# A change to a kernel

A Trainium2 kernel in raw Bass for eight cores. Each change is traced through the code before it is run; then its result is given, and at the end why.

## The inputs

From the reference program:

~~~python
D_MODEL = 1024
BATCH = 1
SEQ = 256
DEPTH = 1
MIX_WIDTH = D_MODEL
ATT_HEADS = 8
ATT_HEAD_DIM = 64
IDX_HEADS = 8
IDX_DIM = 64
TOPK_MAX = 256
RET_HEADS = 4
RET_QK_DIM = 128
RET_V_DIM = 128
ROPE_THETA = 10000.0
Q_BLOCK = 128
RET_CHUNK = 128
PEER_HEADS = 8
PEER_NKEYS = 128
PEER_KEY_DIM = 256
PEER_HALF = PEER_KEY_DIM // 2
PEER_TOPK = 16
N_EXPERTS = PEER_NKEYS * PEER_NKEYS
N_MOD = 6
EPS = 1e-6
IN_SPLITS = (ATT_HEADS * ATT_HEAD_DIM, ATT_HEADS * ATT_HEAD_DIM, ATT_HEADS * ATT_HEAD_DIM,
             IDX_HEADS * IDX_DIM, IDX_DIM, IDX_HEADS,
             RET_HEADS * RET_QK_DIM, RET_HEADS * RET_QK_DIM, RET_HEADS * RET_V_DIM, RET_HEADS * RET_V_DIM)
IN_COLS = (3 * ATT_HEADS * ATT_HEAD_DIM + IDX_HEADS * IDX_DIM + IDX_DIM + IDX_HEADS
           + 2 * RET_HEADS * RET_QK_DIM + 2 * RET_HEADS * RET_V_DIM)
kernel_name = "hymba_dsa_retnet_peer_adaln"
_drawn_inputs = setup_inputs
def setup_inputs(seed: int = 0) -> dict:
    key = jax.random.key(seed)
    ks = jax.random.split(key, 13)
    f = jnp.float32
    d = D_MODEL
    nrm = jax.random.normal
    return {
        "x": nrm(ks[0], (BATCH, SEQ, d), f),
        "c": nrm(ks[1], (BATCH, d), f),
        "w_ada": nrm(ks[2], (DEPTH, d, N_MOD * d), f) * (0.5 * d ** -0.5),
        "b_ada": 0.01 * nrm(ks[3], (DEPTH, N_MOD * d), f),
        "norm_mix_g": 1.0 + 0.01 * nrm(ks[4], (DEPTH, d), f),
        "w_in": nrm(ks[5], (DEPTH, d, IN_COLS), f) * d ** -0.5,
        "w_out": nrm(ks[6], (DEPTH, MIX_WIDTH, d), f) * MIX_WIDTH ** -0.5,
        "norm_ffn_g": 1.0 + 0.01 * nrm(ks[7], (DEPTH, d), f),
        "w_pq": nrm(ks[8], (DEPTH, d, PEER_HEADS * PEER_KEY_DIM), f) * d ** -0.5,
        "sub_keys": nrm(ks[9], (DEPTH, PEER_HEADS, 2, PEER_NKEYS, PEER_HALF), f) * PEER_HALF ** -0.5,
        "u_emb": nrm(ks[10], (DEPTH, N_EXPERTS, d), f) * d ** -0.5,
        "v_emb": nrm(ks[11], (DEPTH, N_EXPERTS, d), f) * PEER_HEADS ** -0.5,
        "norm_final_g": 1.0 + 0.01 * nrm(ks[12], (d,), f),
    }
def setup_inputs(seed=0):
    import zlib
    import numpy as np
    out = dict(_drawn_inputs(seed))
    spreads = {}
    factors = {'b_ada': 4.701, 'norm_mix_g': 8.0, 'norm_ffn_g': 26.604, 'norm_final_g': 33.309}
    for name, (base, spread) in spreads.items():
        noise = np.random.default_rng([zlib.crc32(name.encode()), seed]).standard_normal(out[name].shape)
        drawn = base * np.exp(spread * noise) if base else spread * noise
        out[name] = __import__('jax').numpy.asarray(drawn.astype(out[name].dtype))
    for name, factor in factors.items():
        out[name] = (out[name] * factor).astype(out[name].dtype)
    return out
~~~

## The kernel

This version passes the check below. Parts that the changes do not touch are left out, as marked.

~~~python
from contextlib import ExitStack
import numpy as np
import concourse.bass as bass
from concourse import mybir
F32 = mybir.dt.float32
U32 = mybir.dt.uint32
ALU = mybir.AluOpType
ACT = mybir.ActivationFunctionType
AX_X = mybir.AxisListType.X
CORES = 8
P = 128
D = 1024
KC = D // P
T = 256
TC = T // P
TO = T // CORES
TE = T + TO
G = P // TO
DQ = D // G
ATT_H, ATT_D = 8, 64
RET_H, RET_D = 4, 128
TOPK = min(256, T // 4)
PEER_H, NKEYS, PTOP = 8, 128, 16
QUADS = PEER_H // G
N_EXPERTS = NKEYS * NKEYS
N_MOD = 6
SH_M, SC_M, GT_M, SH_F, SC_F, GT_F = range(N_MOD)
EPS = 1e-6
NEG = -1.0e30
TAKEN = -3.0e38
UNIT = 2048
PITCH = UNIT + 64
RING = 14
LHS_RING = 4
W_IN = ("qi", "ka", "qa", "va", "kr", "qr", "vr", "gr")
ROW_MODS = (GT_M, SC_F, SH_F)
STREAM = (("mod", SC_M), ("mod", SH_M), ("in", "qi"), ("in", "ka"), ("modT", GT_M), ("in", "qa"), ("in", "va"),
          ("in", "kr"), ("modT", SC_F), ("in", "qr"), ("in", "vr"), ("modT", SH_F), ("in", "gr"), ("out", 0), ("pq", 0),
          ("pq", 1), ("gate", GT_F))
UNITS_OF = {"mod": 4, "modT": 4, "in": 2, "out": 4, "pq": 4, "gate": 2}
FIRST_UNIT = {}
USER = []
# ... lines 43 to 46 left out
        USER.append((_pe, sum(u[0] == _pe for u in USER) + 1))
N_UNITS = len(USER)
PE_UNITS = sum(u[0] for u in USER)
N_GATHERS = QUADS * PTOP
TAIL = N_UNITS + N_GATHERS
TAIL_K = KC // 2
EIDS_AT = (0, PTOP // 2, PTOP)
FFN_GAIN_ROW = N_MOD * G
FIN_GAIN_ROW = FFN_GAIN_ROW + G
N_ROWS = FIN_GAIN_ROW + G
OWN = dict(c=(0, 8), half=(8, 10), quarter=(10, 14), row=(14, 15), token_of=(15, 16), token=(16, 17), decay=(17, 18),
           row_of_chunk=(18, 20))
OWN_W = 20
TAB = dict(att=(0, 128), ret=(128, 384))
TAB_W = 384
OWN_TAB = dict(att=(0, 64), ret=(64, 192))
KIWI = ATT_D + ATT_H
def build(nc, own_in, xT, stream, gate_whole, gate_halves, keys_in, rows_in, cols_in, kiwi_in, tables, experts, out):
    with ExitStack() as ctx:
        def sb(name, *dims, dt=F32):
            return ctx.enter_context(nc.sbuf_tensor(name, [P, *dims], dt))
        def sem(name):
            return ctx.enter_context(nc.semaphore(name))
        ring = [sb(f"ring{s}", UNIT) for s in range(RING)]
# ... lines 71 to 73 left out
        ident, same_token = sb("ident", P), sb("same_token", P)
# ... lines 75 to 77 left out
        rows = sb("rows", DQ)
# ... lines 79 to 81 left out
        c_col, c_tmp, c_row = sb("c_col", KC), sb("c_tmp", KC), sb("c_row", D)
# ... lines 83 to 85 left out
        mod = sb("mod", N_MOD, DQ)
        gains = sb("gains", 2, DQ)
        mix_scale, mix_shift = sb("mix_scale", KC), sb("mix_shift", KC)
        x_own = sb("x_own", DQ)
        shared_w = 6400
        shared = sb("shared", shared_w)
        top = [0]
        def part(*dims, again=False):
            if again:
                top[0] = 0
            n = int(np.prod(dims))
            at = top[0]
            top[0] += n
            assert top[0] <= shared_w, top[0]
            v = shared[:, at:at + n]
            if len(dims) == 2:
                v = v.rearrange("p (a b) -> p a b", a=dims[0])
            return v
# ... lines 104 to 113 left out
        gained, out_row = u_prod[:, DQ:2 * DQ], u_prod[:, 2 * DQ:3 * DQ]
# ... lines 115 to 123 left out
        row_max, row_sum = sb("row_max", QUADS), sb("row_sum", QUADS)
        mixT = sb("mixT", KC, TO)
        inner, innerT = sb("inner", T), sb("innerT", TC, P)
        gate, centred, ret, sq_junk = sb("gate", P), sb("centred", P), sb("ret", P), sb("sq_junk", P)
        g_mean, g_var = sb("g_mean", 1), sb("g_var", 1)
        x1, hf, hfT, wide_junk = sb("x1", DQ), sb("hf", DQ), sb("hfT", 2, P), sb("wide_junk", DQ)
        ss, rs, eps = sb("ss", 1), sb("rs", 1), sb("eps", 1)
        val = sb("val", QUADS * 2, PTOP)
        idx, idx_f = sb("idx", QUADS * 2, PTOP, dt=U32), sb("idx_f", QUADS * 2, PTOP)
        cval, cpos, cpos_8 = sb("cval", QUADS, PTOP), sb("cpos", QUADS, PTOP, dt=U32), sb("cpos_8", 8, dt=U32)
        rank, rank_f = sb("rank", QUADS * 2, PTOP, dt=U32), sb("rank_f", QUADS * 2, PTOP)
        pick_key = sb("pick_key", QUADS * 2, PTOP)
        eid = sb("eid", N_GATHERS, dt=U32)
# ... lines 137 to 140 left out
        ps = ctx.enter_context(nc.psum_tensor("ps", [P, 8, 512], F32))
        def owned(name):
            return own[:, OWN[name][0]:OWN[name][1]]
        def tb(name):
            return tab[:, TAB[name][0]:TAB[name][1]]
        def own_tb(name):
            return own_tab[:, OWN_TAB[name][0]:OWN_TAB[name][1]]
        iota = key_at[:, 0:PTOP]
        def unit(n):
            return ring[n % RING]
        def tail_block(k):
            at = k - TAIL_K
            return unit(TAIL + at // 2)[:, D * (at % 2):D * (at % 2) + D]
        def made(part):
            return units_used, USER[FIRST_UNIT[part] + UNITS_OF[part[0]] - 1][1]
        def used(n):
            pe, count = USER[n] if n < N_UNITS else (True, PE_UNITS + n - N_UNITS + 1)
            return units_used if pe else mod_units_used, count
        MEAN, GAINS, C_ROW, X_OWN, OWN_ROWS = 7, 2, (0, 1), 3, 0
        MOD = {SC_M: 6, SH_M: 5, GT_M: 0, SC_F: 1, SH_F: 3, GT_F: 4}
        MODT = {SC_M: 3, SH_M: 4}
        KI_RAW, WI, KI, KIT = 7, 6, 4, 4
        Q = {"qi": 5, "qa": 6, "qr": 6}
        QT = {"qi": 3, "qa": 6, "qr": 6}
        KEYS = (0, 1)
        KT = {"ka": (4, 3), "kr": (5, 4)}
        VALUES = (2, 7)
        INDEX, ISC, LOGITS, PROBT, ATT = 7, 5, 5, 4, 3
        INNER, INNERT, GR, RET, RETT = 3, 4, 5, 6, 4
        MIXED, SUMS, HFT, QRYT, SCORE = 5, 6, 4, 7, 3
        QRY = (2, 6)
        SPREAD, EXPERTS = (0, 1), 5
        own_loaded, x_loaded = sem("own_loaded"), sem("x_loaded")
        counted, ident_ready, token_rows_ready = sem("counted"), sem("ident_ready"), sem("token_rows_ready")
        distance_ready, decay_exp = sem("distance_ready"), sem("decay_exp")
        x_own_ready, x_own_copied = sem("x_own_ready"), sem("x_own_copied")
        own_tab_ready, own_tab_copied = sem("own_tab_ready"), sem("own_tab_copied")
        rows_cleared, rows_loaded, cols_loaded = sem("rows_cleared"), sem("rows_loaded"), sem("cols_loaded")
        kiwi_loaded, tab_loaded = sem("kiwi_loaded"), sem("tab_loaded")
        keys_loaded = sem("keys_loaded")
        slot_loaded = [sem(f"slot_loaded{s}") for s in range(RING)]
        gathered = [sem(f"gathered{s}") for s in range(RING)]
        tail_loaded = [sem(f"tail_loaded{k}") for k in range(TAIL_K, KC)]
        last_loaded = sem("last_loaded")
        units_used, mod_units_used = sem("units_used"), sem("mod_units_used")
        v_chain, s_chain = sem("v_chain"), sem("s_chain")
        c_exp, c_ready, means_ready = sem("c_exp"), sem("c_ready"), sem("mean_w_ready")
        squared, mean_ready, eps_ready, root_ready = (sem("squared"), sem("mean_ready"), sem("eps_ready"),
                                                      sem("root_ready"))
        gains_ready, gains_copied = sem("gains_ready"), sem("gains_copied")
        mod_ready, mod_copied, modT_ready = sem("mod_ready"), sem("mod_copied"), sem("modT_ready")
        gate_ready = sem("gate_ready")
        affine_ready, h_even, h_odd = sem("affine_ready"), sem("h_even"), sem("h_odd")
        ki_raw_ready, ki_raw_copied, c_spread, c_row_copied = (sem("ki_raw_ready"), sem("ki_raw_copied"), sem("c_spread"),
                                                               sem("c_row_copied"))
        mod_col_ready = sem("mod_col_ready")
        ki_ready, ki_rotated, wi_ready, wi_copied = sem("ki_ready"), sem("ki_rotated"), sem("wi_ready"), sem("wi_copied")
        q_rotated = {w: sem(f"{w}_rotated") for w in ("qi", "qa", "qr")}
# ... lines 199 to 213 left out
        x1_squares, x1_sums, x1_root = sem("x1_squares"), sem("x1_sums"), sem("x1_root")
        hf_ready, hfT_ready, hfT_copied = sem("hf_ready"), sem("hfT_ready"), sem("hfT_copied")
        qry_copied, qryT_ready, qryT_copied, score_copied = (sem("qry_copied"), sem("qryT_ready"), sem("qryT_copied"),
                                                             sem("score_copied"))
        scored = sem("scored")
        spread_ready, spread_copied = sem("spread_ready"), sem("spread_copied")
        eid_ready, gate_low, gate_exp = sem("eid_ready"), sem("gate_low"), sem("gate_exp")
        dot_ready, gelu_ready, lhs_ready = sem("dot_ready"), sem("gelu_ready"), sem("lhs_ready")
        x2_squares, x2_sums, x2_root = sem("x2_squares"), sem("x2_sums"), sem("x2_root")
        x2_scale, out_ready, out_scaled, stored = sem("x2_scale"), sem("out_ready"), sem("out_scaled"), sem("stored")
        def gather_landed(e, j):
            e.wait_ge(gathered[j % RING], 16 * (j // RING + 1))
        block = ctx.enter_context(nc.Block())
        @block.sync
        def _(sp):
            sp.dma_start(own[:], own_in).then_inc(own_loaded, 16)
            for n in range(N_UNITS):
                if n >= RING:
                    sp.wait_ge(*used(n - RING))
                if n == FIRST_UNIT["in", "qi"]:
                    sp.dma_start(tab[:], tables).then_inc(tab_loaded, 16)
                sp.dma_start(unit(n)[:], stream[n, :, 0:UNIT]).then_inc(slot_loaded[n % RING], 16)
            sp.wait_ge(out_ready, 1)
            sp.dma_start(out[:, 0:P], out_row[:, 0:P]).then_inc(stored, 16)
            sp.wait_ge(stored, 32)
        @block.gpsimd
        def _(pool):
            pool.iota(key_at[:], [[1, T]], base=0, channel_multiplier=0, allow_small_or_imprecise_dtypes=True
                      ).then_inc(counted, 1)
            pool.iota(token_at[:], [[0, G], [1, TO]], base=0, channel_multiplier=0, allow_small_or_imprecise_dtypes=True
                      ).then_inc(counted, 1)
            pool.memset(rows[:], 0.0).then_inc(rows_cleared, 1)
            pool.dma_start(in_cols[:], cols_in).then_inc(cols_loaded, 16)
            pool.wait_ge(rows_cleared, 1)
            pool.dma_start(rows[0:N_ROWS, :], rows_in).then_inc(rows_loaded, 16)
            pool.dma_start(kiwi[:], kiwi_in).then_inc(kiwi_loaded, 16)
            for j in range(N_GATHERS):
                n = N_UNITS + j
                if j in EIDS_AT:
                    pool.wait_ge(eid_ready, EIDS_AT.index(j) + 1)
                pool.wait_ge(*used(n - RING))
                pool.indirect_dma_start(out=unit(n)[:], out_offset=None, in_=experts,
                                        in_offset=bass.IndirectOffsetOnAxis(ap=eid[:, j:j + 1], axis=0)
                                        ).then_inc(gathered[j % RING], 16)
            for k in range(TAIL_K, KC - 1):
                if k % 2 == 0:
                    pool.wait_ge(*used(TAIL + (k - TAIL_K) // 2 - RING))
                pool.dma_start(tail_block(k), gate_whole[k - TAIL_K]).then_inc(tail_loaded[k - TAIL_K], 16)
            for half, landed in enumerate((tail_loaded[-1], last_loaded)):
                pool.dma_start(tail_block(KC - 1)[:, D // 2 * half:D // 2 * half + D // 2], gate_halves[half]
                               ).then_inc(landed, 16)
        @block.scalar
        def _(e):
            def copy(to, source, done):
                e.activation(to, source, ACT.Copy).then_inc(done, 1)
            e.dma_start(h[:], xT).then_inc(x_loaded, 16)
            e.wait_ge(own_loaded, 16)
            e.activation(c_tmp[:], owned("c"), ACT.Exp, scale=-1.0).then_inc(c_exp, 1)
# ... lines 272 to 276 left out
            for i in range(2):
                half = slice(i * KC // 2, (i + 1) * KC // 2)
                e.activation(squares[:, half, :], h[:, half, :], ACT.Square).then_inc(squared, 1)
            e.wait_ge(x_own_ready, 1)
            copy(x_own[:], ps[:, X_OWN, 0:DQ], x_own_copied)
# ... lines 282 to 298 left out
            copy(kiT[:], ps[:, KIT, 0:T], kiT_copied)
            def copy_keys(w, to):
                for c in range(TC):
                    e.wait_ge(kT_ready[w], c + 1)
                    copy(to[:, :, P * c:P * c + P], ps[:, KT[w][c], :].rearrange("p (g s) -> p g s", g=4), kT_copied[w])
            def copy_values(w, to):
                e.wait_ge(*made(("in", w)))
                for c in range(TC):
                    copy(to[:, c, :], ps[:, VALUES[c], :], v_copied[w])
# ... lines 308 to 323 left out
            e.wait_ge(*made(("in", "gr")))
            e.dma_start(keys, keys_in).then_inc(keys_loaded, 16)
            e.activation(gate[:], ps[:, GR, 0:P], ACT.Exp, scale=-1.0).then_inc(gr_exp, 1)
            e.wait_ge(g_eps, 1)
# ... lines 328 to 333 left out
            e.wait_ge(x1_sums, 1)
            e.activation(rs[:], ps[:, SUMS, 0:1], ACT.Sqrt, bias=eps[:]).then_inc(x1_root, 1)
            e.wait_ge(hfT_ready, 1)
            copy(hfT[:], ps[:, HFT, 0:T].rearrange("p (i t) -> p i t", i=2), hfT_copied)
# ... lines 338 to 340 left out
            for q in range(QUADS):
# ... lines 342 to 344 left out
                copy(qryT[:, q, :], ps[:, QRYT, 2 * P * q:2 * P * q + 2 * P], qryT_copied)
                e.wait_ge(scored, q + 1)
                copy(score[:, 2 * q:2 * q + 2, :],
                     ps[:, SCORE, 2 * NKEYS * q:2 * NKEYS * q + 2 * NKEYS].rearrange("p (w n) -> p w n", w=2), score_copied)
# ... lines 349 to 356 left out
            e.preload_act_table(ACT.Sqrt)
            e.wait_ge(x2_sums, 1)
            e.activation(rs[:], ps[:, SUMS, 0:1], ACT.Sqrt, bias=eps[:]).then_inc(x2_root, 1)
            e.wait_ge(x2_scale, 1)
            e.activation(out_row[:, P:DQ], gained[:, P:DQ], ACT.Copy, scale=rs[:]).then_inc(out_scaled, 1)
            e.wait_ge(out_scaled, 1)
            e.dma_start(out[:, P:DQ], out_row[:, P:DQ]).then_inc(stored, 16)
        @block.vector
        def _(e):
            steps = [0]
            def link(ins):
                steps[0] += 1
                ins.then_inc(v_chain, 1)
                e.wait_ge(v_chain, steps[0])
# ... lines 371 to 373 left out
            e.wait_ge(counted, 2)
            e.tensor_scalar(ident[:], key_at[:, 0:P], owned("row"), None, ALU.is_equal).then_inc(ident_ready, 1)
            e.tensor_scalar(distance[:], key_at[:], owned("token"), None, ALU.subtract).then_inc(distance_ready, 1)
            link(e.tensor_scalar(same_token[:], token_at[:], owned("token_of"), None, ALU.is_equal))
# ... lines 378 to 382 left out
                e.tensor_scalar(spread_w[:, dq, :], same_token[:], owned("quarter")[:, dq:dq + 1], None, ALU.mult)
# ... lines 384 to 394 left out
            def mod_columns(m):
                return ps[:, MODT[m], 0:2 * P].rearrange("p (i g t) -> p g i t", i=2, g=G)[:, :, :, 0]
            def by_quarter(columns):
                return columns.rearrange("p (g i) -> p g i", g=G)
# ... lines 399 to 405 left out
            for k in range(1, KC, 2):
                e.tensor_scalar(h[:, k, :], h[:, k, :], mix_scale[:, k:k + 1], mix_shift[:, k:k + 1], ALU.mult,
                                ALU.add).then_inc(h_odd, 1)
            def rotate(out, source, cos_sin, n, w, done, count=1):
                a = rot_a[:, 0:2 * n * w].rearrange("p (n z w) -> p n z w", n=n, z=2)
                b = rot_b[:, 0:2 * n * w].rearrange("p (n z w) -> p n z w", n=n, z=2)
                cos = cos_sin[:, None, None, 0:w].to_broadcast([P, n, 2, w])
                sin = cos_sin[:, None, None, w:2 * w].to_broadcast([P, n, 2, w])
                e.tensor_tensor(a, source, cos, ALU.mult)
                link(e.tensor_tensor(b, source, sin, ALU.mult))
                e.tensor_tensor(out[:, :, 0, :], a[:, :, 0, :], b[:, :, 1, :], ALU.subtract)
                e.tensor_tensor(out[:, :, 1, :], b[:, :, 0, :], a[:, :, 1, :], ALU.add).then_inc(done, 1)
                e.wait_ge(done, count)
            def pairs(v, n, w):
                return v.rearrange("p (n z w) -> p n z w", n=n, z=2)
            def row_modulation(i):
                for k in range(KC):
                    n = FIRST_UNIT["modT", ROW_MODS[i]] + k // 2
                    if k % 2 == 0:
                        e.wait_ge(slot_loaded[n % RING], 16 * (n // RING + 1))
                    w = unit(n)[:, D * (k % 2):D * (k % 2) + D]
                    last = e.tensor_tensor_reduce(w, w, c_row[:], 1.0, 0.0, ALU.mult, ALU.add, mod_col[:, i, k:k + 1])
                    if k % 2:
                        last.then_inc(mod_units_used, 1)
                e.wait_ge(*used(n))
                e.tensor_tensor(mod_col[:, i, :], mod_col[:, i, :], in_cols[:, 1 + i, :], ALU.add).then_inc(mod_col_ready, 1)
            e.wait_ge(c_row_copied, 1)
            e.wait_ge(tab_loaded, 16)
# ... lines 434 to 441 left out
            def rotate_query(w):
                e.wait_ge(*made(("in", w)))
                n = P // RET_D if w == "qr" else P // ATT_D
                rotate(pairs(q_rot[w][:], n, 64 // n), pairs(ps[:, Q[w], 0:P], n, 64 // n),
                       own_tb("ret" if w == "qr" else "att"), n, 64 // n, q_rotated[w])
            def place_query(w):
                e.wait_ge(qT_ready[w], 1)
                source = ps[:, QT[w], 0:P].rearrange("p (g t) -> p g t", g=G)
                e.tensor_tensor(q_diag[w][:], source[:, :, None, :].to_broadcast([P, G, 2, TO]),
                                owned("half")[:, None, :, None].to_broadcast([P, G, 2, TO]),
                                ALU.mult).then_inc(q_placed[w], 1)
            def rotate_keys(w, n, width):
                e.wait_ge(*made(("in", w)))
                for c in range(TC):
                    table = tb("att" if w == "ka" else "ret")
                    rotate(pairs(rot_key[:, c, :], n, width), pairs(ps[:, KEYS[c], :], n, width),
                           table[:, 2 * width * c:2 * width * c + 2 * width], n, width, k_rotated[w], c + 1)
# ... lines 459 to 503 left out
            link(e.tensor_tensor_reduce(sq_junk[:], centred[:], centred[:], 1.0 / RET_D, 0.0, ALU.mult, ALU.add, g_var[:]))
            e.tensor_scalar(g_var[:], g_var[:], EPS, None, ALU.add).then_inc(g_eps, 1)
            e.wait_ge(g_root, 1)
            link(e.reciprocal(g_var[:], g_var[:]))
            e.scalar_tensor_tensor(out=ret[:], in0=centred[:], scalar=g_var[:], in1=gate[:], op0=ALU.mult,
                                   op1=ALU.mult).then_inc(ret_ready, 1)
            e.wait_ge(gains_copied, 1)
            e.wait_ge(mod_copied, 5)
            link(e.scalar_tensor_tensor(out=mod[:, SC_F, :], in0=mod[:, SC_F, :], scalar=1.0, in1=gains[:, 0, :],
                                        op0=ALU.add, op1=ALU.mult))
            def add_and_square(source, gate_of, base, to, done):
                link(e.tensor_tensor(to, source, gate_of, ALU.mult))
                link(e.tensor_tensor(to, to, base, ALU.add))
                e.tensor_tensor_reduce(wide_junk[:], to, to, 1.0 / D, 0.0, ALU.mult, ALU.add, ss[:]).then_inc(done, 1)
            e.wait_ge(x_own_copied, 1)
            e.wait_ge(mod_copied, 5)
            e.wait_ge(*made(("out", 0)))
            add_and_square(ps[:, MIXED, 0:DQ], mod[:, GT_M, :], x_own[:], x1[:], x1_squares)
            e.wait_ge(x1_root, 1)
            link(e.reciprocal(rs[:], rs[:]))
            link(e.scalar_tensor_tensor(out=hf[:], in0=x1[:], scalar=rs[:], in1=mod[:, SC_F, :], op0=ALU.mult,
                                        op1=ALU.mult))
            e.tensor_tensor(hf[:], hf[:], mod[:, SH_F, :], ALU.add).then_inc(hf_ready, 1)
            def first8(values, indices, source):
                link(e.max(values[:, 0:8], source))
                return e.max_index(indices[:, 0:8], values[:, 0:8], source)
            def next8(values, indices, source):
                link(e.match_replace(source, values[:, 0:8], source, TAKEN))
                link(e.max(values[:, 8:16], source))
                return e.max_index(indices[:, 8:16], values[:, 8:16], source)
            def add_pairs(q, n, out):
                link(e.tensor_tensor(out.rearrange("p (a b) -> p a b", a=n),
                                     val[:, 2 * q, 0:n, None].to_broadcast([P, n, n]),
                                     val[:, 2 * q + 1, None, 0:n].to_broadcast([P, n, n]), ALU.add))
# ... lines 538 to 578 left out
            def weigh(j):
                e.wait_ge(gelu_ready, j + 1)
                if j >= LHS_RING:
                    e.wait_ge(*used(N_UNITS + j - LHS_RING))
                e.tensor_scalar(lhs[j % LHS_RING][:], same_token[:, 0:TO], gelus[:, j:j + 1], gates[:, j:j + 1], ALU.mult,
                                ALU.mult).then_inc(lhs_ready, 1)
# ... lines 585 to 590 left out
                e.tensor_tensor_reduce(u_prod, unit(n)[:, 0:D], h_spread, 1.0, 0.0, ALU.mult, ALU.add,
                                       dots[:, j:j + 1]).then_inc(dot_ready, 1)
                weigh(j)
            expert_sum = u_prod[:, 0:DQ]
            e.wait_ge(*used(N_UNITS + N_GATHERS - 1))
            link(e.tensor_copy(expert_sum, ps[:, EXPERTS, 0:DQ]))
            e.wait_ge(gate_ready, 1)
            add_and_square(ps[:, MOD[GT_F], 0:DQ], expert_sum, x1[:], hf[:], x2_squares)
            link(e.tensor_tensor(gained, hf[:], gains[:, 1, :], ALU.mult))
            e.wait_ge(x2_root, 1)
            e.reciprocal(rs[:], rs[:]).then_inc(x2_scale, 1)
            e.wait_ge(x2_scale, 1)
            e.tensor_scalar(out_row[:, 0:P], gained[:, 0:P], rs[:], None, ALU.mult).then_inc(out_ready, 1)
        @block.tensor
        def _(e):
            def loaded(n):
                e.wait_ge(slot_loaded[n % RING], 16 * (n // RING + 1))
            def quarter(g):
                return slice(TO * g, TO * g + TO)
            def spread_row(at, row):
                for dq in range(G):
                    last = e.matmul(ps[quarter(dq), GAINS, at:at + DQ], ident[:, row + dq:row + dq + 1].to_broadcast([P, TO]),
                                    rows[:], start=True, stop=True)
                return last
# ... lines 615 to 624 left out
                        last.then_inc(units_used, 1)
                for dq in range(G):
                    last = e.matmul(ps[quarter(dq), MOD[m], 0:DQ],
                                    ident[:, G * m + dq:G * m + dq + 1].to_broadcast([P, TO]), rows[:], start=False,
                                    stop=True)
                last.then_inc(mod_ready, 1)
            def gate_product(k, dq, w, **flags):
                return e.matmul(ps[quarter(dq), MOD[GT_F], 0:DQ], c_col[:, k:k + 1].to_broadcast([P, TO]), w, **flags)
            def open_gate():
                for k in range(TAIL_K):
                    n = FIRST_UNIT["gate", GT_F] + k // 2
                    if k % 2 == 0:
                        loaded(n)
                    for dq in range(G):
                        first = D * (k % 2) + DQ * dq
                        last = gate_product(k, dq, unit(n)[:, first:first + DQ], start=(k == 0), stop=False)
                    if k % 2:
                        last.then_inc(units_used, 1)
                for dq in range(G):
                    e.matmul(ps[quarter(dq), MOD[GT_F], 0:DQ],
                             ident[:, G * GT_F + dq:G * GT_F + dq + 1].to_broadcast([P, TO]), rows[:], start=False,
                             stop=False)
            def gate_block(k):
                e.wait_ge(tail_loaded[k - TAIL_K], 16)
                for dq in range(G):
                    if k == KC - 1 and dq == G // 2:
                        e.wait_ge(last_loaded, 16)
                    last = gate_product(k, dq, tail_block(k)[:, DQ * dq:DQ * dq + DQ], start=False, stop=(k == KC - 1))
                return last
            def own(k):
                return h[:, k, T:TE]
            def input_unit(w, k):
                n = FIRST_UNIT["in", w] + 2 * k // KC
                if k % (KC // 2) == 0:
                    loaded(n)
                at = 512 * (k % (KC // 2))
                return unit(n)[:, at:at + 512]
            def project_own(w, bank):
                for k in range(KC):
                    block_w = input_unit(w, k)
                    for g in range(G):
                        last = e.matmul(ps[quarter(g), bank, 0:P], own(k), block_w[:, P * g:P * g + P], start=(k == 0),
                                        stop=(k == KC - 1))
                    if k % (KC // 2) == KC // 2 - 1:
                        last.then_inc(units_used, 1)
            def project_all(w, banks, among=None):
                for k in range(KC):
                    block_w = input_unit(w, k)
                    for c in range(TC):
                        last = e.matmul(ps[:, banks[c], :], h[:, k, P * c:P * c + P], block_w, start=(k == 0),
                                        stop=(k == KC - 1))
                    if k % (KC // 2) == KC // 2 - 1:
                        last.then_inc(units_used, 1)
                    if among and k == KC // 2:
                        among()
            def turn(bank, at, source):
                return e.transpose(ps[:, bank, at:at + P], source, ident[:])
            def spread_columns(columns, width, out):
                for k in range(KC):
                    last = e.matmul(out(k), columns[:, k:k + 1].to_broadcast([P, width]), ident[:], start=True, stop=True)
                return last
            e.wait_ge(ident_ready, 1)
            e.wait_ge(c_ready, 1)
            spread_columns(c_col, P, lambda k: ps[:, C_ROW[k // 4], P * (k % 4):P * (k % 4) + P]).then_inc(c_spread, 1)
            e.wait_ge(x_loaded, 16)
            for k in range(KC):
# ... lines 691 to 702 left out
            for i, m in enumerate((SC_M, SH_M)):
                e.wait_ge(mod_copied, i + 1)
                turn(MODT[m], 0, mod[:, m, 0:P])
                turn(MODT[m], P, mod[:, m, P:2 * P]).then_inc(modT_ready, 1)
            e.wait_ge(tab_loaded, 16)
            e.wait_ge(token_rows_ready, 1)
# ... lines 709 to 731 left out
            def turn_index():
                e.wait_ge(ki_rotated, TC)
                for c in range(TC):
                    last = turn(KIT, P * c, ki2[:, c, :])
                last.then_inc(kiT_ready, 1)
                e.wait_ge(q_rotated["qi"], 1)
                turn(QT["qi"], 0, q_rot["qi"][:]).then_inc(qT_ready["qi"], 1)
            project_all("ka", KEYS, turn_index)
            def head_scores(w, bank, key_of, done):
                for g in range(G):
                    half = slice(2 * TO * (g % 2), 2 * TO * (g % 2) + 2 * TO)
                    last = e.matmul(ps[half, bank, T * (g // 2):T * (g // 2) + T],
                                    q_diag[w][:, g].rearrange("p e t -> p (e t)"), key_of(g), start=True, stop=True)
                last.then_inc(done, 1)
            e.wait_ge(kiT_copied, 1)
            e.wait_ge(q_placed["qi"], 1)
# ... lines 748 to 754 left out
            def turn_keys(w):
                for c in range(TC):
                    e.wait_ge(k_rotated[w], c + 1)
                    for g in range(4):
                        last = turn(KT[w][c], P * g, rot_key[:, c, P * g:P * g + P])
                    last.then_inc(kT_ready[w], 1)
# ... lines 761 to 784 left out
            def turn_retention():
                turn_keys("kr")
                e.wait_ge(q_rotated["qr"], 1)
                turn(QT["qr"], 0, q_rot["qr"][:]).then_inc(qT_ready["qr"], 1)
# ... lines 789 to 813 left out
            for k in range(KC):
# ... lines 815 to 823 left out
                if k % 2:
                    last.then_inc(units_used, 1)
            def sum_quarters(squares_of, done):
                e.wait_ge(squares_of, 1)
                e.matmul(ps[:, SUMS, 0:1], same_token[:], ss[:], start=True, stop=True).then_inc(done, 1)
            sum_quarters(x1_squares, x1_sums)
            e.wait_ge(hf_ready, 1)
# ... lines 831 to 838 left out
            for q in range(QUADS):
# ... lines 840 to 855 left out
                for w in range(2):
                    for g in range(G):
                        at = NKEYS * (2 * q + w)
                        last = e.matmul(ps[quarter(g), SCORE, at:at + NKEYS],
                                        qryT[:, q, P * w + TO * g:P * w + TO * g + TO], keys[:, 2 * (2 * g + q) + w, :],
                                        start=True, stop=True)
                last.then_inc(scored, 1)
            e.wait_ge(mod_copied, 4)
            open_gate()
            for j in range(N_GATHERS):
                n = N_UNITS + j
                if j == N_GATHERS - 1:
                    gate_block(TAIL_K)
                gather_landed(e, j)
                e.wait_ge(lhs_ready, j + 1)
                for dq in range(G):
                    first = D + DQ * dq
                    last = e.matmul(ps[quarter(dq), EXPERTS, 0:DQ], lhs[j % LHS_RING][:], unit(n)[:, first:first + DQ],
                                    start=(j == 0), stop=(j == N_GATHERS - 1))
                last.then_inc(units_used, 1)
            for k in range(TAIL_K + 1, KC):
                last = gate_block(k)
            last.then_inc(gate_ready, 1)
            sum_quarters(x2_squares, x2_sums)
def _tables():
    t = np.arange(T, dtype=np.float32)
    att = (1.0 / (np.float32(10000.0) ** (np.arange(0, ATT_D, 2, dtype=np.float32) / ATT_D))).astype(np.float32)
    ret = (1.0 / (np.float32(10000.0) ** np.linspace(0.0, 1.0, RET_D // 2, dtype=np.float32))).astype(np.float32)
    def cos_sin(inv):
        ang = t[:, None] * inv[None, :]
        return np.concatenate([np.cos(ang), np.sin(ang)], axis=1).astype(np.float32)
    def keys(cs):
        return cs.reshape(TC, P, -1).transpose(1, 0, 2).reshape(P, -1)
    cs_att, cs_ret = cos_sin(att), cos_sin(ret)
    log_g = np.log(1.0 - 2.0 ** (-5.0 - np.arange(RET_H, dtype=np.float64)))
    p = np.arange(P)
    same = [p[:, None] // 64 == np.arange(2)[None, :], p[:, None] // TO == np.arange(G)[None, :], p[:, None], p[:, None] % TO]
    out = []
    for core in range(CORES):
        first = TO * core
        out.append(np.concatenate([*same, first + p[:, None] % TO, -log_g[p // TO, None],
                                   p[:, None] + P * np.arange(TC)[None, :] - first], axis=1).astype(np.float32))
    return out, np.concatenate([keys(cs_att), keys(cs_ret)], axis=1)
def kernel(x, c, w_ada, b_ada, norm_mix_g, w_in, w_out, norm_ffn_g, w_pq, sub_keys, u_emb, v_emb, norm_final_g):
    import concourse.bacc as bacc
    from concourse.bass_utils import run_bass_kernel_spmd as run
    x, c, w_ada, b_ada, norm_mix_g, w_in, w_out, norm_ffn_g, w_pq, sub_keys, u_emb, v_emb, norm_final_g = (
        np.asarray(a) for a in (x, c, w_ada, b_ada, norm_mix_g, w_in, w_out, norm_ffn_g, w_pq, sub_keys,
                                u_emb, v_emb, norm_final_g))
    def columns(v):
        return v.reshape(-1, P).T
    def units(w, per):
        return w.reshape(-1, per, P, w.shape[1]).transpose(0, 2, 1, 3).reshape(-1, P, UNIT)
    at = dict(qa=0, ka=512, va=1024, qi=1536, ki=2048, wi=2112, qr=2120, kr=2632, vr=3144, gr=3656)
    source = {("mod", m): units(w_ada[0][:, m * D:m * D + D], 2) for m in (SC_M, SH_M)}
    source.update({("modT", m): units(w_ada[0][:, m * D:m * D + D].T, 2) for m in ROW_MODS})
    source.update({("in", w): units(w_in[0][:, at[w]:at[w] + 512], 4) for w in W_IN})
    w_gate = w_ada[0][:, GT_F * D:GT_F * D + D]
# ... lines 914 to 916 left out
    source.update({("pq", q): units(by_quad[:, :, q].reshape(D, D), 2) for q in range(QUADS)})
    def pitched(w):
        return np.pad(w, [(0, 0)] * (w.ndim - 1) + [(0, PITCH - UNIT)])
    kiwi_cols = list(range(at["ki"], at["ki"] + ATT_D)) + [at["wi"] + G * a + g for g in range(G) for a in range(QUADS)]
    xT = x[0].reshape(T, KC, P).transpose(2, 1, 0)
    own_columns, tables = _tables()
    common = {
        "tables": tables,
        "stream": pitched(np.concatenate([source[part] for part in STREAM])),
        "gate_whole": w_gate[TAIL_K * P:(KC - 1) * P].reshape(-1, P, D),
        "gate_halves": w_gate[(KC - 1) * P:].reshape(P, 2, D // 2).transpose(1, 0, 2),
        "keys_in": sub_keys[0].reshape(2 * PEER_H, NKEYS, P).transpose(2, 0, 1),
        "rows_in": np.concatenate([b_ada[0], norm_ffn_g[0], norm_final_g]).reshape(N_ROWS, DQ),
        "cols_in": np.stack([columns(norm_mix_g[0])] + [columns(b_ada[0][m * D:m * D + D]) for m in ROW_MODS], axis=1),
        "kiwi_in": w_in[0][:, kiwi_cols].reshape(KC, P, KIWI).transpose(1, 0, 2),
        "experts": np.concatenate([u_emb[0], v_emb[0]], axis=1),
    }
    common = {name: np.ascontiguousarray(a) for name, a in common.items()}
    maps = []
    for core in range(CORES):
        mine = slice(TO * core, TO * core + TO)
        maps.append({
            **common,
            "xT": np.ascontiguousarray(np.concatenate([xT, xT[:, :, mine]], axis=2)),
            "own_in": np.ascontiguousarray(np.concatenate([columns(c[0]), own_columns[core]], axis=1)),
        })
    nc = bacc.Bacc("TRN2", target_bir_lowering=False, num_devices=1)
    names = ("own_in", "xT", "stream", "gate_whole", "gate_halves", "keys_in", "rows_in", "cols_in", "kiwi_in", "tables", "experts")
    args = [nc.dram_tensor(n, maps[0][n].shape, F32, kind="ExternalInput").ap() for n in names]
    args.append(nc.dram_tensor("out", (P, DQ), F32, kind="ExternalOutput").ap())
    build(nc, *args)
    r = run(nc, maps, core_ids=list(range(CORES)))
    y = [np.asarray(r.results[core]["out"]).reshape(G, TO, DQ).transpose(1, 0, 2).reshape(TO, D) for core in range(CORES)]
    return np.concatenate(y).reshape(1, T, D)
~~~

## The check

Each version is built for the chip and then run in the instruction-level simulator with its race detector on. The run must end, and the outputs must be finite and agree with the reference within bounds. A version can fail by a data race, a semaphore race, a deadlock, NaN or inf, wrong values, a read of memory that it has not written, or a refusal by the build. The simulator fills memory that was never written with NaN and refuses most reads of bytes that still belong to an earlier tile.

## Change 1, to the kernel above

~~~diff
--- before.py
+++ after.py
@@ -50,6 +50,10 @@
 N_GATHERS = QUADS * PTOP
 TAIL = N_UNITS + N_GATHERS
 TAIL_K = KC // 2
+AHEAD = 4
+EARLY = 160
+LATE = DQ - EARLY
+N_EARLY = KC - TAIL_K
 EIDS_AT = (0, PTOP // 2, PTOP)
 FFN_GAIN_ROW = N_MOD * G
 FIN_GAIN_ROW = FFN_GAIN_ROW + G
@@ -61,7 +65,7 @@
 TAB_W = 384
 OWN_TAB = dict(att=(0, 64), ret=(64, 192))
 KIWI = ATT_D + ATT_H
-def build(nc, own_in, xT, stream, gate_whole, gate_halves, keys_in, rows_in, cols_in, kiwi_in, tables, experts, out):
+def build(nc, own_in, xT, stream, gate_early, gate_late, keys_in, rows_in, cols_in, kiwi_in, tables, experts, out):
     with ExitStack() as ctx:
         def sb(name, *dims, dt=F32):
             return ctx.enter_context(nc.sbuf_tensor(name, [P, *dims], dt))
@@ -127,6 +131,7 @@
         gate, centred, ret, sq_junk = sb("gate", P), sb("centred", P), sb("ret", P), sb("sq_junk", P)
         g_mean, g_var = sb("g_mean", 1), sb("g_var", 1)
         x1, hf, hfT, wide_junk = sb("x1", DQ), sb("hf", DQ), sb("hfT", 2, P), sb("wide_junk", DQ)
+        ss_late = sb("ss_late", 1)
         ss, rs, eps = sb("ss", 1), sb("rs", 1), sb("eps", 1)
         val = sb("val", QUADS * 2, PTOP)
         idx, idx_f = sb("idx", QUADS * 2, PTOP, dt=U32), sb("idx_f", QUADS * 2, PTOP)
@@ -148,9 +153,13 @@
         iota = key_at[:, 0:PTOP]
         def unit(n):
             return ring[n % RING]
-        def tail_block(k):
-            at = k - TAIL_K
-            return unit(TAIL + at // 2)[:, D * (at % 2):D * (at % 2) + D]
+        h_row = h[:].rearrange("p k t -> p (k t)")
+        def early_piece(i):
+            if i < N_EARLY - 1:
+                return unit(TAIL)[:, G * EARLY * i:G * EARLY * i + G * EARLY]
+            return h_row[:, 0:G * EARLY]
+        def late_pieces(i0, i1):
+            return h_row[:, G * (EARLY + LATE * i0):G * (EARLY + LATE * i1)]
         def made(part):
             return units_used, USER[FIRST_UNIT[part] + UNITS_OF[part[0]] - 1][1]
         def used(n):
@@ -180,8 +189,8 @@
         keys_loaded = sem("keys_loaded")
         slot_loaded = [sem(f"slot_loaded{s}") for s in range(RING)]
         gathered = [sem(f"gathered{s}") for s in range(RING)]
-        tail_loaded = [sem(f"tail_loaded{k}") for k in range(TAIL_K, KC)]
-        last_loaded = sem("last_loaded")
+        early_loaded = [sem(f"early_loaded{i}") for i in range(N_EARLY)]
+        late_loaded, last_loaded = sem("late_loaded"), sem("last_loaded")
         units_used, mod_units_used = sem("units_used"), sem("mod_units_used")
         v_chain, s_chain = sem("v_chain"), sem("s_chain")
         c_exp, c_ready, means_ready = sem("c_exp"), sem("c_ready"), sem("mean_w_ready")
@@ -189,7 +198,7 @@
                                                       sem("root_ready"))
         gains_ready, gains_copied = sem("gains_ready"), sem("gains_copied")
         mod_ready, mod_copied, modT_ready = sem("mod_ready"), sem("mod_copied"), sem("modT_ready")
-        gate_ready = sem("gate_ready")
+        gate_early_ready, gate_late_ready = sem("gate_early_ready"), sem("gate_late_ready")
         affine_ready, h_even, h_odd = sem("affine_ready"), sem("h_even"), sem("h_odd")
         ki_raw_ready, ki_raw_copied, c_spread, c_row_copied = (sem("ki_raw_ready"), sem("ki_raw_copied"), sem("c_spread"),
                                                                sem("c_row_copied"))
@@ -219,7 +228,8 @@
         spread_ready, spread_copied = sem("spread_ready"), sem("spread_copied")
         eid_ready, gate_low, gate_exp = sem("eid_ready"), sem("gate_low"), sem("gate_exp")
         dot_ready, gelu_ready, lhs_ready = sem("dot_ready"), sem("gelu_ready"), sem("lhs_ready")
-        x2_squares, x2_sums, x2_root = sem("x2_squares"), sem("x2_sums"), sem("x2_root")
+        x2_early_squares, x2_late_squares = sem("x2_early_squares"), sem("x2_late_squares")
+        x2_sums, x2_root = sem("x2_sums"), sem("x2_root")
         x2_scale, out_ready, out_scaled, stored = sem("x2_scale"), sem("out_ready"), sem("out_scaled"), sem("stored")
         def gather_landed(e, j):
             e.wait_ge(gathered[j % RING], 16 * (j // RING + 1))
@@ -230,6 +240,8 @@
             for n in range(N_UNITS):
                 if n >= RING:
                     sp.wait_ge(*used(n - RING))
+                if n >= AHEAD:
+                    sp.wait_ge(slot_loaded[(n - AHEAD) % RING], 16 * ((n - AHEAD) // RING + 1))
                 if n == FIRST_UNIT["in", "qi"]:
                     sp.dma_start(tab[:], tables).then_inc(tab_loaded, 16)
                 sp.dma_start(unit(n)[:], stream[n, :, 0:UNIT]).then_inc(slot_loaded[n % RING], 16)
@@ -255,13 +267,12 @@
                 pool.indirect_dma_start(out=unit(n)[:], out_offset=None, in_=experts,
                                         in_offset=bass.IndirectOffsetOnAxis(ap=eid[:, j:j + 1], axis=0)
                                         ).then_inc(gathered[j % RING], 16)
-            for k in range(TAIL_K, KC - 1):
-                if k % 2 == 0:
-                    pool.wait_ge(*used(TAIL + (k - TAIL_K) // 2 - RING))
-                pool.dma_start(tail_block(k), gate_whole[k - TAIL_K]).then_inc(tail_loaded[k - TAIL_K], 16)
-            for half, landed in enumerate((tail_loaded[-1], last_loaded)):
-                pool.dma_start(tail_block(KC - 1)[:, D // 2 * half:D // 2 * half + D // 2], gate_halves[half]
-                               ).then_inc(landed, 16)
+            pool.wait_ge(*used(TAIL - RING))
+            pool.wait_ge(scored, QUADS)
+            for i in range(N_EARLY):
+                pool.dma_start(early_piece(i), gate_early[i]).then_inc(early_loaded[i], 16)
+            pool.dma_start(late_pieces(0, N_EARLY - 1), gate_late[:, 0:G * LATE * (N_EARLY - 1)]).then_inc(late_loaded, 16)
+            pool.dma_start(late_pieces(N_EARLY - 1, N_EARLY), gate_late[:, G * LATE * (N_EARLY - 1):]).then_inc(last_loaded, 16)
         @block.scalar
         def _(e):
             def copy(to, source, done):
@@ -511,14 +522,15 @@
             e.wait_ge(mod_copied, 5)
             link(e.scalar_tensor_tensor(out=mod[:, SC_F, :], in0=mod[:, SC_F, :], scalar=1.0, in1=gains[:, 0, :],
                                         op0=ALU.add, op1=ALU.mult))
-            def add_and_square(source, gate_of, base, to, done):
+            def add_and_square(source, gate_of, base, to, squares_to, done):
                 link(e.tensor_tensor(to, source, gate_of, ALU.mult))
                 link(e.tensor_tensor(to, to, base, ALU.add))
-                e.tensor_tensor_reduce(wide_junk[:], to, to, 1.0 / D, 0.0, ALU.mult, ALU.add, ss[:]).then_inc(done, 1)
+                e.tensor_tensor_reduce(wide_junk[:, 0:to.shape[-1]], to, to, 1.0 / D, 0.0, ALU.mult, ALU.add,
+                                       squares_to[:]).then_inc(done, 1)
             e.wait_ge(x_own_copied, 1)
             e.wait_ge(mod_copied, 5)
             e.wait_ge(*made(("out", 0)))
-            add_and_square(ps[:, MIXED, 0:DQ], mod[:, GT_M, :], x_own[:], x1[:], x1_squares)
+            add_and_square(ps[:, MIXED, 0:DQ], mod[:, GT_M, :], x_own[:], x1[:], ss, x1_squares)
             e.wait_ge(x1_root, 1)
             link(e.reciprocal(rs[:], rs[:]))
             link(e.scalar_tensor_tensor(out=hf[:], in0=x1[:], scalar=rs[:], in1=mod[:, SC_F, :], op0=ALU.mult,
@@ -594,9 +606,13 @@
             expert_sum = u_prod[:, 0:DQ]
             e.wait_ge(*used(N_UNITS + N_GATHERS - 1))
             link(e.tensor_copy(expert_sum, ps[:, EXPERTS, 0:DQ]))
-            e.wait_ge(gate_ready, 1)
-            add_and_square(ps[:, MOD[GT_F], 0:DQ], expert_sum, x1[:], hf[:], x2_squares)
-            link(e.tensor_tensor(gained, hf[:], gains[:, 1, :], ALU.mult))
+            for columns, gate_made, squares_to, done in (
+                    (slice(0, EARLY), gate_early_ready, ss, x2_early_squares),
+                    (slice(EARLY, DQ), gate_late_ready, ss_late, x2_late_squares)):
+                e.wait_ge(gate_made, 1)
+                add_and_square(ps[:, MOD[GT_F], columns], expert_sum[:, columns], x1[:, columns], hf[:, columns], squares_to,
+                               done)
+                link(e.tensor_tensor(gained[:, columns], hf[:, columns], gains[:, 1, columns], ALU.mult))
             e.wait_ge(x2_root, 1)
             e.reciprocal(rs[:], rs[:]).then_inc(x2_scale, 1)
             e.wait_ge(x2_scale, 1)
@@ -644,12 +660,19 @@
                     e.matmul(ps[quarter(dq), MOD[GT_F], 0:DQ],
                              ident[:, G * GT_F + dq:G * GT_F + dq + 1].to_broadcast([P, TO]), rows[:], start=False,
                              stop=False)
-            def gate_block(k):
-                e.wait_ge(tail_loaded[k - TAIL_K], 16)
+            def gate_early_piece(i):
+                e.wait_ge(early_loaded[i], 16)
                 for dq in range(G):
-                    if k == KC - 1 and dq == G // 2:
-                        e.wait_ge(last_loaded, 16)
-                    last = gate_product(k, dq, tail_block(k)[:, DQ * dq:DQ * dq + DQ], start=False, stop=(k == KC - 1))
+                    last = e.matmul(ps[quarter(dq), MOD[GT_F], 0:EARLY],
+                                    c_col[:, TAIL_K + i:TAIL_K + i + 1].to_broadcast([P, TO]),
+                                    early_piece(i)[:, EARLY * dq:EARLY * dq + EARLY], start=False, stop=(i == N_EARLY - 1))
+                return last
+            def gate_late_piece(i):
+                for dq in range(G):
+                    last = e.matmul(ps[quarter(dq), MOD[GT_F], EARLY:DQ],
+                                    c_col[:, TAIL_K + i:TAIL_K + i + 1].to_broadcast([P, TO]),
+                                    late_pieces(i, i + 1)[:, LATE * dq:LATE * dq + LATE], start=False,
+                                    stop=(i == N_EARLY - 1))
                 return last
             def own(k):
                 return h[:, k, T:TE]
@@ -865,7 +888,7 @@
             for j in range(N_GATHERS):
                 n = N_UNITS + j
                 if j == N_GATHERS - 1:
-                    gate_block(TAIL_K)
+                    gate_early_piece(0)
                 gather_landed(e, j)
                 e.wait_ge(lhs_ready, j + 1)
                 for dq in range(G):
@@ -873,10 +896,18 @@
                     last = e.matmul(ps[quarter(dq), EXPERTS, 0:DQ], lhs[j % LHS_RING][:], unit(n)[:, first:first + DQ],
                                     start=(j == 0), stop=(j == N_GATHERS - 1))
                 last.then_inc(units_used, 1)
-            for k in range(TAIL_K + 1, KC):
-                last = gate_block(k)
-            last.then_inc(gate_ready, 1)
-            sum_quarters(x2_squares, x2_sums)
+            for i in range(1, N_EARLY):
+                last = gate_early_piece(i)
+            last.then_inc(gate_early_ready, 1)
+            e.wait_ge(late_loaded, 16)
+            for i in range(N_EARLY - 1):
+                gate_late_piece(i)
+            e.wait_ge(last_loaded, 16)
+            gate_late_piece(N_EARLY - 1).then_inc(gate_late_ready, 1)
+            e.wait_ge(x2_early_squares, 1)
+            e.matmul(ps[:, SUMS, 0:1], same_token[:], ss[:], start=True, stop=False)
+            e.wait_ge(x2_late_squares, 1)
+            e.matmul(ps[:, SUMS, 0:1], same_token[:], ss_late[:], start=False, stop=True).then_inc(x2_sums, 1)
 def _tables():
     t = np.arange(T, dtype=np.float32)
     att = (1.0 / (np.float32(10000.0) ** (np.arange(0, ATT_D, 2, dtype=np.float32) / ATT_D))).astype(np.float32)
@@ -920,11 +951,12 @@
     kiwi_cols = list(range(at["ki"], at["ki"] + ATT_D)) + [at["wi"] + G * a + g for g in range(G) for a in range(QUADS)]
     xT = x[0].reshape(T, KC, P).transpose(2, 1, 0)
     own_columns, tables = _tables()
+    gate_tail = w_gate[TAIL_K * P:].reshape(N_EARLY, P, G, DQ)
     common = {
         "tables": tables,
         "stream": pitched(np.concatenate([source[part] for part in STREAM])),
-        "gate_whole": w_gate[TAIL_K * P:(KC - 1) * P].reshape(-1, P, D),
-        "gate_halves": w_gate[(KC - 1) * P:].reshape(P, 2, D // 2).transpose(1, 0, 2),
+        "gate_early": gate_tail[..., 0:EARLY].reshape(N_EARLY, P, G * EARLY),
+        "gate_late": gate_tail[..., EARLY:].transpose(1, 0, 2, 3).reshape(P, N_EARLY * G * LATE),
         "keys_in": sub_keys[0].reshape(2 * PEER_H, NKEYS, P).transpose(2, 0, 1),
         "rows_in": np.concatenate([b_ada[0], norm_ffn_g[0], norm_final_g]).reshape(N_ROWS, DQ),
         "cols_in": np.stack([columns(norm_mix_g[0])] + [columns(b_ada[0][m * D:m * D + D]) for m in ROW_MODS], axis=1),
@@ -941,7 +973,7 @@
             "own_in": np.ascontiguousarray(np.concatenate([columns(c[0]), own_columns[core]], axis=1)),
         })
     nc = bacc.Bacc("TRN2", target_bir_lowering=False, num_devices=1)
-    names = ("own_in", "xT", "stream", "gate_whole", "gate_halves", "keys_in", "rows_in", "cols_in", "kiwi_in", "tables", "experts")
+    names = ("own_in", "xT", "stream", "gate_early", "gate_late", "keys_in", "rows_in", "cols_in", "kiwi_in", "tables", "experts")
     args = [nc.dram_tensor(n, maps[0][n].shape, F32, kind="ExternalInput").ap() for n in names]
     args.append(nc.dram_tensor("out", (P, DQ), F32, kind="ExternalOutput").ap())
     build(nc, *args)
~~~

### Trace

1. Hunks in order.
 - Constants: `AHEAD = 4`, `EARLY = 160`, `LATE = 96`, `N_EARLY = 4`.
 - Signature and names: `gate_early`, `gate_late` replace `gate_whole`, `gate_halves`.
 - New SBUF column `ss_late`.
 - `tail_block` gives way to `h_row`, `early_piece`, `late_pieces`: places in `unit(TAIL)` and in `h`.
 - Semaphores: `early_loaded[4]`, `late_loaded`, `last_loaded`, `gate_early_ready`, `gate_late_ready`, `x2_early_squares`, `x2_late_squares`.
 - SP: an added wait on `slot_loaded`.
 - Pool: four early DMAs and two late ones, behind a new wait on `scored`.
 - Vector: `add_and_square` gains `squares_to`; the end runs in two column groups.
 - Tensor: early and late gate products in bank `MOD[GT_F]` = 4; the sum in bank `SUMS` = 6 takes two matmuls.
 - Host: `gate_tail` is cut into the two new inputs.

2. Host layout. `w_gate[512:]` is reshaped to (4, 128, 4, 256): block i, row p, quarter dq, column. `gate_early[i]` is [128, 640], with quarter dq at `160*dq`. `gate_late` is [128, 1536], with piece i at `384*i` and quarter dq at `96*dq` within it. The matmul for piece i uses `c_col` column 4+i, which matches rows 512+128i. First i=0 and last i=3 agree, so shapes and values are right.

3. Destinations. `h_row` holds 8*288 = 2304 floats. `early_piece(0..2)` end at 640, 1280 and 1920 of the 2048 floats in `unit(TAIL)`. `early_piece(3)` is `h_row[0:640]`. `late_pieces(0,3)` is 640..1792, width 1152, and the last is 1792..2176, width 384. All fit, and none overlap.

4. Does the ring slot still hold a gather? The stream has 8+16+12+4+8+2 = 50 units and there are 32 gathers, so `TAIL` = 82, slot 12. `used(68)` is `PE_UNITS + 19`, the end of gather j=18, whose unit is 68. Its PE matmuls wait `lhs_ready` 19. `weigh(18)` follows the dot in Vector order and waits `gelu_ready`. Gathers 32 and up do not exist, so nobody else writes slot 12. Free.

5. Is `h` still being read? The last visible projection is `gr`; after `made(("in", "gr"))` Scalar loads `keys`. The declaration of `keys` is among lines left out, and it may share storage with `h`. Its printed readers are the score matmuls, and `last.then_inc(scored, 1)` follows them for each q. Pool waits `scored` for QUADS = 2. The Trainium skill states in its TensorE page that matmuls complete in program order, so this covers every score matmul. Whether some other unseen name shares `h` cannot be told from the print.

6. SP waits. At n=4 it waits slot 0 for 16; at n=18, slot 0 for 16*(14//14+1) = 32, from the DMA issued at n=14; at n=49, slot 45%14 = 3 for 16*(3+1) = 64, from n=45. Each is an earlier DMA of the same queue, and nothing needed for it comes later. Each slot has one unfinished load at a time, since `used(n-14)` implies that the previous load was consumed. No cycle and no ambiguous count.

7. Pool and PE progress. Scoring precedes `open_gate` and the gathers, so `scored` reaches 2 without the tail. Early piece 0 needs gather 18 only, and PE asks for it before gather 31's matmul. Gather 31 was issued before the tail DMAs. Each of the six tail DMAs has its own semaphore, so 16 means landed. No deadlock.

8. Accumulation in bank 4. `open_gate` writes columns 0:256 of each quadrant with `start=(k == 0)`, then the bias rows. Early pieces add to 0:160 and late pieces to 160:256, with no new start, so their bits remain set. Each column gets all eight k blocks. The values are complete.

9. Vector's scratch. The first reduction writes `wide_junk[0:160]` and `ss`; the second writes `wide_junk[0:96]` and `ss_late`, after several linked steps. `hf`, `x1`, `gained` and `expert_sum` are taken by disjoint columns. The `x1` call passes `ss`, and its PE read finished before `x1_root`. In bank 6 the first sum starts and the second adds after `x2_late_squares`; Scalar reads only after `x2_sums`. `ss_late` is written before it is read. Nothing wrong here.

10. Bank 4 between PE and Vector. PE does `last = gate_early_piece(i)`, then `last.then_inc(gate_early_ready, 1)`. Vector, after `e.wait_ge(gate_made, 1)`, runs `e.tensor_tensor(to, source, gate_of, ALU.mult)` with `ps[:, 4, 0:160]` on all four quadrants. Meanwhile PE's next waits are `e.wait_ge(late_loaded, 16)` and, after three pieces, `e.wait_ge(last_loaded, 16)`. Its writes go to `ps[quarter(dq), 4, 160:256]`: the same bank, the same four quadrants. Is there an edge from Vector's read to these writes?

11. `late_loaded` comes from Pool's DMA. Pool waited `used(68)` and `scored`, neither raised by Vector's gate read. `x2_early_squares` is raised after that read, but PE waits for it only after all four late pieces. So no edge exists. Vector also copies `expert_sum` before its read, which can delay it into the moment when the late data has landed. The Trainium skill says in its PSUM page that disjoint columns of one bank and quadrant still collide between two engines, that the hardware does not arbitrate, and that guarding must go by bank × quadrant. Column separation therefore does not close it.

12. Could timing alone keep them apart? The large late DMA moves 128*1152*4 = 589,824 bytes, queued behind early pieces, so the read may often finish first. But that DMA was issued without regard to Vector and can be complete when PE arrives. That is an unordered conflict, though not a certain overlap on each run.

13. For comparison, in the score bank the printed Scalar order is the copy of `qryT` for q, the copy of `score` for q, then the next `qryT`. That chain can keep the q=1 score writes behind the q=0 read, though the PE waits are left out. The gate bank has no such chain. The second Vector read of bank 4, in 160:256, follows `gate_late_ready` on PE's final gate matmul and is clean.

14. Weighing: space growth is one column; addresses, counts and values hold. The one fault found is Vector's early read of bank 4 against PE's late writes to it, unordered. The forecast is a PSUM bank conflict reported by the race detector; the remaining doubt is whether the detector judges by order or by actual overlap.

Verdict before the run: it fails with a data race (chance of passing: 24 in 100).

### Result

The version failed with a data race.

~~~text
PsumBankConflict: PSUM bank conflict (core 0): PE WRITE(ps) and the earlier DVE READ(ps) both use PSUM bank 4, partitions 0-31, and nothing orders them: the earlier instruction is DVE instruction #321 and engine PE is only synchronized with DVE instructions through #319.
Prior Instruction I-1057 : DVE TensorTensor wait:S[gate_early_ready]>=1 out=[dt.float32@hf_set:[[256, 128], [1, 160]]] in=[dt.float32@ps_set+2048:[[4096, 128], [1, 160]], dt.float32@shared_set+1024:[[6400, 128], [1, 160]]] op=AluOpType.mult  update:S[v_chain]++1
Current Instruction I-1983 :  PE Matmult wait:S[late_loaded]>=16 out=[dt.float32@ps_set+2208:[[4096, 32], [1, 96]]] in=[dt.float32@h_set+640:[[2304, 128], [1, 96]], dt.float32@c_col_set+4:[[8, 128], [0, 32]]] start_tensor_calc=False stop_tensor_calc=False tile_size=(128, 32) tile_position=(0, 0) 
~~~

## Trying a fix

Steps 10 and 11 found it: DVE #321 reads `ps_set+2048` (bank 4, columns 0 to 159) after `gate_early_ready`; PE I-1983, waiting only `late_loaded`, writes columns from 160 there. PE knows DVE through #319, so it must wait for `x2_early_squares` first.

~~~diff
--- before.py
+++ after.py
@@ -901,9 +901,9 @@
             last.then_inc(gate_early_ready, 1)
             e.wait_ge(late_loaded, 16)
+            e.wait_ge(x2_early_squares, 1)
             for i in range(N_EARLY - 1):
                 gate_late_piece(i)
             e.wait_ge(last_loaded, 16)
             gate_late_piece(N_EARLY - 1).then_inc(gate_late_ready, 1)
-            e.wait_ge(x2_early_squares, 1)
             e.matmul(ps[:, SUMS, 0:1], same_token[:], ss[:], start=True, stop=False)
             e.wait_ge(x2_late_squares, 1)
~~~

`x2_early_squares` rises after Vector's linked read of bank 4, so all late gate matmuls now follow it. Vector needs only the last gather and `gate_early_ready` to raise it, both already signalled by PE, so no cycle arises. The wait is moved, and still precedes the read of `ss`. The remaining doubt is the part that the stopped run never reached: late accumulation after the early `stop`, and the two-matmul sum. Chance of passing: 90 in 100.

The patched version stopped with an error in the simulator.

~~~text
RuntimeError: I-1984: start=False matmul into ps outside an open accumulation group in that PSUM bank (none started, already stopped, or the data belongs to another group): missing start=True?
~~~

### A second try, on top of the first

The bank conflict is no longer what stops the run; an accumulation fault that it hid now shows. I-1984 is likely the first late matmul. `open_gate` starts one group per quadrant over columns 0:256 of bank 4, and `gate_early_piece(3)` passes `stop=True`, although only 0:160 are complete. `gate_late_piece(0)` then adds to 160:256 with `start=False`, outside an open group. The early `stop` set it off; step 8 followed only the written bits. Withholding that stop would make Vector read an open group. A repair should give each column part its own start, bias and stop. Bank 7 serves: its last use is `QRYT`, and the score matmuls need `qryT`, so they likely wait for both copies out of it. With the banks apart, the first try's early wait can return to the sum.

~~~diff
--- before.py
+++ after.py
@@ -179,5 +179,5 @@
         MIXED, SUMS, HFT, QRYT, SCORE = 5, 6, 4, 7, 3
         QRY = (2, 6)
-        SPREAD, EXPERTS = (0, 1), 5
+        SPREAD, EXPERTS, GATE_LATE = (0, 1), 5, 7
         own_loaded, x_loaded = sem("own_loaded"), sem("x_loaded")
         counted, ident_ready, token_rows_ready = sem("counted"), sem("ident_ready"), sem("token_rows_ready")
@@ -607,9 +607,9 @@
             e.wait_ge(*used(N_UNITS + N_GATHERS - 1))
             link(e.tensor_copy(expert_sum, ps[:, EXPERTS, 0:DQ]))
-            for columns, gate_made, squares_to, done in (
-                    (slice(0, EARLY), gate_early_ready, ss, x2_early_squares),
-                    (slice(EARLY, DQ), gate_late_ready, ss_late, x2_late_squares)):
+            for bank, columns, gate_made, squares_to, done in (
+                    (MOD[GT_F], slice(0, EARLY), gate_early_ready, ss, x2_early_squares),
+                    (GATE_LATE, slice(EARLY, DQ), gate_late_ready, ss_late, x2_late_squares)):
                 e.wait_ge(gate_made, 1)
-                add_and_square(ps[:, MOD[GT_F], columns], expert_sum[:, columns], x1[:, columns], hf[:, columns], squares_to,
+                add_and_square(ps[:, bank, columns], expert_sum[:, columns], x1[:, columns], hf[:, columns], squares_to,
                                done)
                 link(e.tensor_tensor(gained[:, columns], hf[:, columns], gains[:, 1, columns], ALU.mult))
@@ -646,5 +646,7 @@
                 last.then_inc(mod_ready, 1)
             def gate_product(k, dq, w, **flags):
-                return e.matmul(ps[quarter(dq), MOD[GT_F], 0:DQ], c_col[:, k:k + 1].to_broadcast([P, TO]), w, **flags)
+                e.matmul(ps[quarter(dq), MOD[GT_F], 0:EARLY], c_col[:, k:k + 1].to_broadcast([P, TO]), w[:, 0:EARLY], **flags)
+                return e.matmul(ps[quarter(dq), GATE_LATE, EARLY:DQ], c_col[:, k:k + 1].to_broadcast([P, TO]),
+                                w[:, EARLY:DQ], **flags)
             def open_gate():
                 for k in range(TAIL_K):
@@ -658,7 +660,8 @@
                         last.then_inc(units_used, 1)
                 for dq in range(G):
-                    e.matmul(ps[quarter(dq), MOD[GT_F], 0:DQ],
-                             ident[:, G * GT_F + dq:G * GT_F + dq + 1].to_broadcast([P, TO]), rows[:], start=False,
-                             stop=False)
+                    for bank, columns in ((MOD[GT_F], slice(0, EARLY)), (GATE_LATE, slice(EARLY, DQ))):
+                        e.matmul(ps[quarter(dq), bank, columns],
+                                 ident[:, G * GT_F + dq:G * GT_F + dq + 1].to_broadcast([P, TO]), rows[:, columns],
+                                 start=False, stop=False)
             def gate_early_piece(i):
                 e.wait_ge(early_loaded[i], 16)
@@ -670,5 +673,5 @@
             def gate_late_piece(i):
                 for dq in range(G):
-                    last = e.matmul(ps[quarter(dq), MOD[GT_F], EARLY:DQ],
+                    last = e.matmul(ps[quarter(dq), GATE_LATE, EARLY:DQ],
                                     c_col[:, TAIL_K + i:TAIL_K + i + 1].to_broadcast([P, TO]),
                                     late_pieces(i, i + 1)[:, LATE * dq:LATE * dq + LATE], start=False,
@@ -901,9 +904,9 @@
             last.then_inc(gate_early_ready, 1)
             e.wait_ge(late_loaded, 16)
-            e.wait_ge(x2_early_squares, 1)
             for i in range(N_EARLY - 1):
                 gate_late_piece(i)
             e.wait_ge(last_loaded, 16)
             gate_late_piece(N_EARLY - 1).then_inc(gate_late_ready, 1)
+            e.wait_ge(x2_early_squares, 1)
             e.matmul(ps[:, SUMS, 0:1], same_token[:], ss[:], start=True, stop=False)
             e.wait_ge(x2_late_squares, 1)
~~~

Banks 4 and 7 now each hold a whole group: a start at k = 0, the bias, and a stop on their last block. Vector reads bank 4 while PE writes bank 7, so the first conflict stays closed, and it reads bank 7 only after `gate_late_ready`. Semaphore counts and SBUF space are unchanged. The risk is an unprinted reader of bank 7 that PE has not waited for, or a fault in the end of the kernel not yet reached. Chance of passing: 86 in 100.

The patched version passed the check.

The pass confirms that separate banks and separate groups answer both messages; the patched version was not run on a chip. It cures the conflict and adds no order between PE and Vector. It gives up bank 7 and turns the 20 matmuls of `open_gate` into 40. The first try's wait for `x2_early_squares` is needed only while the late writes share bank 4 with Vector's early read; the late writes to bank 7 need no such wait. Bank 7 being free rested on left-out lines.

## Why change 1 failed

Two engines' accesses to one PSUM bank and quadrant need an order, whatever columns they take; the first message and the Trainium skill's PSUM page give this rule. Before the change, one `gate_ready` followed every gate matmul.

The second message gives another rule, the simulator's: a `start=False` matmul issued like the late ones here needs an accumulation group still open in its bank. Before the change, the only `stop` of the gate product came with its last k block.

On a chip, an overlap would raise `PSUM_COLLISION` and can corrupt the read, so the chip is at risk from the first fault. The same page says that the stop flag has no observable effect there, so the second is a fault for the check.

The trace in hindsight. Step 10 found the pair and step 11 decided it, by showing that neither `late_loaded` nor `x2_early_squares` orders PE's late writes behind Vector's read.

Step 8 holds for the written bits but leaves out the `stop` of the last early piece, which closed the group before the late pieces. The first run stopped ahead of that fault, and the first try uncovered it.

Step 5 rested on left-out lines for where `keys` lives, and step 13 on left-out PE waits. Step 14's doubt is settled: the check judges by order.

To carry over. When one accumulated PSUM result is split so that another engine reads the first columns while TensorE still writes the rest, check that the two parts lie in different banks (or quadrants) or that a semaphore raised after the read holds the later writes. Check also that the first part's `stop` does not close the group that the second part still adds to.
